# A change to a kernel

A Trainium2 kernel in raw Bass. Each change is traced through the code before it is run; then its result is given, and at the end why.

## The inputs

From the reference program:

~~~python
D_MODEL = 1024
BATCH = 1
SEQ = 512
DEPTH = 2
CHUNK = 64
Q_BLOCK = 128
HEAD_DIM = 64
N_HEADS_DIFF = 4
DIFF_V_DIM = 2 * HEAD_DIM
N_HEADS_SB = 8
N_HEADS_FOX = 8
W_DIFF = N_HEADS_DIFF * DIFF_V_DIM
W_SB = N_HEADS_SB * HEAD_DIM
W_FOX = N_HEADS_FOX * HEAD_DIM
D_MIX = W_DIFF + W_SB + W_FOX
ROT_DIM = HEAD_DIM // 4
ROPE_THETA = 500000.0
NORM_EPS = 1e-6
IN_SPLITS = [W_DIFF, W_DIFF, W_DIFF, W_DIFF,
             W_SB, W_SB, W_SB, W_SB,
             W_FOX, W_FOX, W_FOX, W_FOX,
             N_HEADS_FOX]
D_IN = sum(IN_SPLITS)
GRID_W = 64
CTX_LEN = 256
N_MIXERS = 4
EPS = 1e-6
NEG_INF = -1e30
F32 = jnp.float32
HY_ORDER = 2
HY_SHORT = 3
HY_EMB = 33
HY_FFN = 64
HY_FAST_DECAY = 0.3
HY_SLOW_DECAY = 1.5
HY_TARGET = 1e-2
HY_SHIFT = 0.05
SW_HQ = 16
SW_HKV = 4
SW_REP = SW_HQ // SW_HKV
SW_HD = 64
SW_WINDOW = 128
SW_BLOCK = SW_WINDOW
ROPE_BASE = 10000.0
GD_H = 8
GD_DK = 128
GD_DV = 128
GD_QK = GD_H * GD_DK
GD_V = GD_H * GD_DV
GD_CONV = 3
GD_CHUNK = 64
def setup_inputs(seed=0):
    out = dict(first_inputs(seed))
    for name, value in second_inputs(seed + 1).items():
        if name != "x":
            out[name + "_2"] = value
    return out
def setup_inputs(seed=0):
    import zlib
    import numpy as np
    out = dict(_drawn_inputs(seed))
    spreads = {}
    factors = {'diff_subln': 3.566,
     'ctx_2': 4.753,
     'ada_b_2': 3.944,
     'norm1_w_2': 8.0,
     'norm2_w_2': 39.707,
     'final_norm_w_2': 8.675,
     'hy_b_in_2': 7.938,
     'hy_short_b_2': 7.566,
     'hy_ffn_b1_2': 5.915,
     'hy_ffn_b2_2': 4.331,
     'hy_sin_freq_2': 8.0,
     'hy_b_out_2': 64.0,
     'sw_sink_2': 8.0}
    for name, (base, spread) in spreads.items():
        noise = np.random.default_rng([zlib.crc32(name.encode()), seed]).standard_normal(out[name].shape)
        drawn = base * np.exp(spread * noise) if base else spread * noise
        out[name] = jnp.asarray(drawn.astype(out[name].dtype))
    for name, factor in factors.items():
        out[name] = (out[name] * factor).astype(out[name].dtype)
    return out
~~~

## The kernel

This version passes the check below. Parts that the changes do not touch are left out, as marked.

~~~python
from contextlib import ExitStack
import math
import numpy as np
import concourse.bass as bass
from concourse import mybir
F32 = mybir.dt.float32
BF16 = mybir.dt.bfloat16
ALU = mybir.AluOpType
ACT = mybir.ActivationFunctionType
AX_X = mybir.AxisListType.X
P = 128
D = 1024
KD = D // P
T = 512
TC = 256
# ... lines 16 to 29 left out
    at = 0
# ... lines 31 to 40 left out
def shape_constants():
# ... lines 42 to 49 left out
    rc, rs = np.ones((64, T), np.float32), np.zeros((64, T), np.float32)
# ... lines 51 to 68 left out
    for n, L in (("l", T), ("c", TC)):
        half = L // 2
        even, odd, t, s = 2 * np.arange(half), 2 * np.arange(half) + 1, np.arange(half), np.arange(half + 1)
        turn = lambda f, x: 2 * np.pi * ((x[:, None] * f[None, :]) % (4 * L)) / (4 * L)
# ... lines 73 to 98 left out
    def __init__(self, at=0):
        self.at = at
# ... lines 101 to 108 left out
        self.last = None
        self.phase = 0
        self.loop = None
    def mark(self, sem=None):
        sem = sem or f"{self.name}_step"
        self.counts[sem] = self.counts.get(sem, 0) + 1
        self.last = (self.sems[sem], self.counts[sem])
        return self.sems[sem]
# ... lines 117 to 119 left out
        self.last = None
# ... lines 121 to 132 left out
    first, last = A.sems["_range"]
# ... lines 134 to 137 left out
PHASE_SEMS = ["arrived", "pe_step", "act_step", "dve_step", "pool_step",
              "const_in", "const2_in", "psum_full", "act_out", "dve_out", "squares", "squares_v", "stat", "rstd", "scaled", "h_ready",
              "scores", "maxima", "probs", "weights", "turned", "turned_out", "o_full", "o_out",
              "a_ready", "b_ready", "c_ready", "d_ready", "e_ready", "f_ready", "g_ready",
# ... lines 142 to 148 stand in the diff
        S["phase_open"] = ctx.enter_context(nc.semaphore("phase_open"))
        S["resumed"] = ctx.enter_context(nc.semaphore("resumed"))
        for i in range(WSLOTS + XSLOTS):
# ... lines 152 to 162 left out
        XT_, CT_, HT_, W_ = total.take(KD * T), total.take(KD * TC), total.take(KD * (T + TC)), total.take(WSLOTS * WCH)
        ID_, ON_, GV_, LV_, LS_, MOD_ = (total.take(P), total.take(P), total.take(N_GV), total.take(N_LV),
                                         total.take(DEPTH * N_LV), total.take(2 * 96))
        MISC_ = total.take(96)
        SC_ = total.take(KD * 32)
        IDB_ = total.take(64)
        AR_ = total.at
        AR_END = 53150
        M = ctx.enter_context(nc.sbuf_tensor("mem", [P, AR_END], F32))
        ps = ctx.enter_context(nc.psum_tensor("ps", [P, 8, 512], F32))
        def v(at, *dims, p=P, p0=0):
            n = int(np.prod(dims))
            x = M[p0:p0 + p, at:at + n]
            if len(dims) == 2:
                x = x.rearrange("p (a b) -> p a b", b=dims[1])
            if len(dims) == 3:
                x = x.rearrange("p (a b c) -> p a b c", b=dims[1], c=dims[2])
            return x
        XT, CT, HT = v(XT_, KD, T), v(CT_, KD, TC), v(HT_, KD, T + TC)
        HTL = v(HT_, KD, T)
# ... lines 183 to 189 left out
        IDENT, ONES = v(ID_, P), v(ON_, P)
        MISC = v(MISC_, 96)
# ... lines 192 to 195 left out
        def gv(name, i=0, n=1, p=P):
            at = GV_ + GLOBAL_COLS[name][0] + i
            return M[0:p, at:at + n]
        def lv(name, i=0, n=1, p=P):
            at = LV_ + LAYER_COLS[name][0] + i
            return M[0:p, at:at + n]
# ... lines 202 to 205 left out
        eps_col = MISC[:, 0:1]
        one_col = MISC[:, 1:2]
        mm = nc.tensor.matmul
        tr = nc.tensor.transpose
        act = nc.scalar.activation
        tt, ts, stt = nc.vector.tensor_tensor, nc.vector.tensor_scalar, nc.vector.scalar_tensor_tensor
# ... lines 212 to 267 left out
        for n, s_ in enumerate(PLACE):
# ... lines 269 to 272 left out
        def act_setup(A):
            e = A.e
            loads = [(v(ID_, P), a["k_ident"]), (v(GV_, N_GV), a["k_gvec"]), (v(LS_, DEPTH * N_LV), a["k_lvec"]),
                     (XT, a["x"])]
# ... lines 277 to 280 left out
            act(SC[:, :, 0:2], gv("c", 0, 16).rearrange("p (k s) -> p k s", s=2), ACT.Silu).then_inc(A.mark(), 1)
            for k in range(KD):
                act(SQ[:, k, :], XT[:, k, :], ACT.Square).then_inc(A.mark("squares"), 1)
            end_phase(A)
        def dve_setup(A):
            nc.vector.memset(v(SC_, KD * 32), 0.0).then_inc(A.mark("a_ready"), 1)
            nc.vector.memset(ONES, 1.0).then_inc(A.mark("a_ready"), 1)
            nc.vector.memset(MISC[:, 0:1], EPS).then_inc(A.mark(), 1)
            nc.vector.memset(MISC[:, 1:2], 1.0).then_inc(A.mark(), 1)
            nc.vector.memset(MISC[:, 2:3], 0.0).then_inc(A.mark(), 1)
# ... lines 291 to 313 stand in the diff
        GT_ = hm.take(12 * 512)
        VN_ = hm.take(12 * 512)
# ... lines 316 to 322 left out
        QT, KT, GT = v(QT_, 12, 512), v(KT_, 12, 512), v(GT_, 12, 512)
# ... lines 324 to 329 left out
        HOT = MISC[:, 16:24]
# ... lines 331 to 335 left out
        SMALL = MISC[:, 32:96]
        HK = [(kind, which, t) for kind in range(3) for which in "qkvg" for t in range(4)]
        HWHO = ["act" if w == "g" else "dve" if (w == "v" or t % 2) else "act" for _, w, t in HK]
# ... lines 339 to 346 stand in the diff
                if j >= 4:
                    who = HWHO[j - 4]
                    A.e.wait_ge(S[f"{who}_out"], nth(HWHO, j - 4))
                kind, w, t = HK[j]
                for k in range(KD):
                    if j == 0:
                        A.e.wait_ge(S["h_ready"], k + 1)
                    if w == "v":
                        m = mm(ps[:, j % 4, :], HTL[:, k, t * P:(t + 1) * P], Wc[s][:, k, :],
                               start=(k == 0), stop=(k == KD - 1))
                    else:
                        m = mm(ps[:, j % 4, :], Wc[s][:, k, t * P:(t + 1) * P], HTL[:, k, :],
# ... lines 359 to 362 left out
                if j == 3:
                    A.e.wait_ge(S["const2_in"], 16)
                    for k in range(KD):
                        m = mm(ps[0:8, 7, :], WFF[:, k, :], HTL[:, k, :], start=(k == 0), stop=(k == KD - 1))
# ... lines 367 to 369 left out
                if j == 28:
                    A.e.wait_ge(S["g_ready"], 8)
                    mm(ps[:, 7, 0:2], ONES, SMALL[:, 0:2], start=True, stop=True).then_inc(A.mark("d_ready"), 1)
# ... lines 373 to 392 left out
        def dve_mod_cols(A, l, c):
# ... lines 394 to 397 left out
            tt(dst, MTURN.rearrange("p (a b) -> p a b", b=32)[:, :, 0:2],
               lv("ada_b", 16 * c, 16).unsqueeze(2).to_broadcast([P, 16, 2]), ALU.add).then_inc(A.mark(), 1)
        SQ = v(QT_, KD, 512)
# ... lines 401 to 407 stand in the diff
                             (v(TMP_ + 512, 512), a["k_masks"])):
                e.dma_start(dst, src).then_inc(S["const_in"], 16)
            for j in range(len(HK)):
                if HWHO[j] == "act":
                    A.e.wait_ge(S["psum_full"], j + 1)
                    fn = {"g": ACT.Silu}.get(HK[j][1], ACT.Copy)
                    act(hyb_dest(j), ps[:, j % 4, :], fn, scale=0.125 if HK[j][1] == "q" else 1.0)\
                        .then_inc(A.mark("act_out"), 1)
                if j == 35:
                    A.e.wait_ge(S["d_ready"], 1)
                    act(SMALL[:, 2:4], ps[:, 7, 0:2], ACT.Exp).then_inc(A.mark("a_ready"), 1)
                if j == 11:
                    FT = SMALLROW
                    A.e.wait_ge(S["b_ready"], 1)
                    act(FT[1], FT[1], ACT.Exp, scale=-1.0).then_inc(A.mark(), 1)
                    A.e.wait_ge(*A.last)
                    act(FT[1], FT[1], ACT.Ln, bias=MISC[0:8, 1:2]).then_inc(A.mark("c_ready"), 1)
            A.e.wait_ge(S["const_in"], 48)
            end_phase(A)
        def dve_forget_arguments(A):
            FT = SMALLROW
            A.e.wait_ge(S["f_ready"], 1)
            ts(FT[0], ps[0:8, 7, :], lv("f_bias", p=8), None, ALU.add).then_inc(A.mark(), 1)
# ... lines 431 to 456 left out
            nc.vector.tensor_copy(BIAS[64:72], FT[0]).then_inc(A.mark(), 1)
        SMALLROW = [v(TMP_, 512, p=8), v(TMP_ + 512, 512, p=8)]
# ... lines 459 to 467 stand in the diff
            tt(SMALL[:, 1:2], lv("lam_vec", 2), lv("lam_vec", 3), ALU.mult).then_inc(A.mark(), 1)
            tt(SMALL[:, 8:9], lv("subln"), lv("one_minus"), ALU.mult).then_inc(A.mark(), 1)
# ... lines 470 to 486 left out
            tt(SMALL[:, 4:5], SMALL[:, 3:4], SMALL[:, 2:3], ALU.subtract).then_inc(A.mark(), 1)
            A.e.wait_ge(*A.last)
            tt(SMALL[:, 5:6], SMALL[:, 4:5], lv("lam_init"), ALU.subtract).then_inc(A.mark(), 1)
            end_phase(A)
        def rope_tile(r):
            return (QT, KT)[r // 4][:, r % 4, :]
# ... lines 493 to 520 left out
        def pe_attn(A):
            for s in range(len(UN) + LAG):
# ... lines 523 to 538 left out
                if s >= LAG:
# ... lines 540 to 546 left out
                    for c in range(1 if kind == 0 else 2):
                        bank = 4 + (u % 2 if kind == 0 else c)
# ... lines 549 to 568 left out
        def act_attn(A):
            mxn = 0
            for s in range(len(UN) + LAG):
                if s < len(UN):
# ... lines 573 to 578 left out
                    if kind == 1:
                        A.e.wait_ge(S["scores"], s + 1)
                        act(pset[:, :, 512 - kw:512], ps[:, b0:b0 + 2, 0:kw], ACT.Sigmoid, scale=-1.0).then_inc(A.mark("probs"), 1)
                    else:
                        mxn += 1
                        A.e.wait_ge(S["maxima"], mxn)
                        for c in range(2):
                            at = 2 * (s % 4) + c
                            act(pset[:, c, 0:kw], ps[:, b0 + c, 0:kw], ACT.Exp, bias=SMALL[:, 16 + at:17 + at],
                                accum_out=SMALL[:, 32 + at:33 + at]).then_inc(A.mark("probs" if c else None), 1)
# ... lines 589 to 600 left out
        def dve_attn(A):
            def evac_o(hh):
                kind, pair = HEADS[hh]
                A.e.wait_ge(S["o_full"], hh + 1)
                if kind == 0:
                    nc.vector.tensor_copy(QT[:, pair, :], ps[:, 6 + hh % 2, :]).then_inc(A.mark("o_out"), 1)
# ... lines 607 to 612 left out
            for s in range(len(UN) + LAG + 1):
# ... lines 614 to 621 left out
                if 1 <= s <= len(UN):
# ... lines 623 to 626 left out
                    sums = SMALL[:, 32 + 2 * (u % 4):34 + 2 * (u % 4)]
# ... lines 628 to 637 left out
                    else:
                        p0, p1 = pset[:, 0, 0:kw], pset[:, 1, 0:kw]
                        nc.vector.reciprocal(inv, sums).then_inc(A.mark(), 1)
                        A.e.wait_ge(*A.last)
                        if kind == 0:
                            tt(inv[:, 1:2], inv[:, 1:2], SMALL[:, 5:6], ALU.mult).then_inc(A.mark(), 1)
# ... lines 644 to 646 left out
                            stt(p0, p0, inv[:, 0:1], p1, ALU.mult, ALU.add).then_inc(A.mark("weights"), 1)
# ... lines 648 to 650 left out
                if s >= LAG + 2 and (s - LAG - 2) % NQ == 0 and (s - LAG - 2) // NQ >= 1:
                    evac_o((s - LAG - 2) // NQ - 1)
            evac_o(len(HEADS) - 1)
# ... lines 654 to 674 stand in the diff
                            st.done(A)
                        if b >= 2:
                            pe_post_stat(A, b - 2)
                if n < 2:
# ... lines 679 to 729 stand in the diff
                A.e.wait_ge(*scaled)
            tt(XT[:, KD - 1, :], XT[:, KD - 1, :], YS[:, KD - 1, :], ALU.add).then_inc(A.mark("b_ready"), 1)
            end_phase(A)
        def side(n):
            return (T, XT, HTL) if n == 0 else (TC, CT, v(HT_ + KD * T, KD, TC))
        def act_mod_norm(A, n, sq, rs, layer, which, turn, bank=7):
            L, X, H = side(n)
            act_norm(A, X, sq, rs, L, bank, turn)
# ... lines 738 to 752 stand in the diff
        KS_, HE_, H2_, HR_ = ym.take(4096), ym.take(4096), ym.take(513), ym.take(513)
        W3_, FB_ = ym.take(512), ym.take(512)
        assert ym.at <= AR_END, ym.at
# ... lines 756 to 760 left out
        class Hy:
            def __init__(s, n):
                s.n = n
# ... lines 764 to 769 stand in the diff
                s.INV = v(INV_, 4, s.ne * (s.H + 1)).rearrange("p a (f t) -> p a f t", t=s.H + 1)
                s.ALT = v(ALT_, s.H + 1, p=1)
                s.HE = v(HE_, 4, s.ne * 512).rearrange("p a (t n) -> p a t n", n=512)
                s.H2, s.HR = v(H2_, L + 1), v(HR_, L + 1)
                other = (HT_, HT_ + 2048)[n]
                s.KS = [v(KS_, 4 * s.ne, 512), v(other, 4 * s.ne, 512)]
                s.Q_ = (HT_ + KD * T, HT_)[n]
                s.Q = v(s.Q_, 4, 512)
                s.FOLD = v(s.Q_, 8, s.H).rearrange("p (a b) t -> p a b t", a=2)
                s.UT = [v(KS_ + i * 516, L + 2) for i in range(2)]
# ... lines 780 to 792 left out
        def pe_filter(A, y, j, m, bank):
# ... lines 794 to 799 left out
        def dve_filter(A, y, n, j, done, bank, biased=None):
            w = window_slot(A.e, y, n, j)
            for m in range(4):
                A.e.wait_ge(S["filter_full"], done + m + 1)
                tt(y.HE[:, m, j, :], ps[:, bank + m, :], w[:, m, :], ALU.mult).then_inc(A.mark("filter_used"), 1)
# ... lines 805 to 823 left out
        def act_hy_a(A, y):
            e = A.e
            L = y.L
            pairs = [(v(FWD_, 4 * y.ne * y.H), a[f"k_fwd_{y.tag}"]), (v(INV_, 4 * y.ne * (y.H + 1)), a[f"k_inv_{y.tag}"]),
# ... lines 828 to 832 left out
            act_mod_norm(A, y.n, v(KS_, KD, L), v(y.Q_, L), 0, 0, 1)
            for r in range(2):
                A.e.wait_ge(S["b_ready"], r + 1)
                act(v(H2_, L, p=(64, P)[r]), v(y.Q_, L, p=(64, P)[r]), ACT.Sin).then_inc(A.mark("c_ready"), 1)
            for j in range(24):
# ... lines 838 to 842 left out
                act(y.UT[j % 2][:, 1:L + 1], ps[:, j % 4, 0:L], ACT.Identity, bias=gv("hy_b_in", j)).then_inc(A.mark("act_out"), 1)
                if j == 3:
                    A.e.wait_ge(S["e_ready"], 2)
                    load_filter_out(e, S["const_in"], 0)
            A.e.wait_ge(S["const_in"], 16 * 9)
# ... lines 848 to 854 stand in the diff
            for j in range(24):
                if j % 4 == 0:
# ... lines 857 to 859 left out
                for k in range(KD):
                    if j == 0:
                        A.e.wait_ge(S["h_ready"], k + 1)
                    m = mm(ps[:, j % 4, 0:L], Wc[s][:, k, (j % 4) * P:(j % 4 + 1) * P], H[:, k, :],
# ... lines 864 to 886 left out
        PI2_HI = 6.28125
        PI2_LO = TWO_PI - PI2_HI
# ... lines 889 to 895 stand in the diff
                x, n = v(y.Q_, L, p=rows), v(y.Q_ + 512, L, p=rows)
                src = ps[0:rows, 6 - r, 0:L]
                ts(x, src, gv("ffn_b1" if r == 0 else "ffn_b2", p=rows), gv("freq", r, p=rows), ALU.add, ALU.mult).then_inc(A.mark(), 1)
# ... lines 899 to 903 left out
                stt(x, n, -PI2_HI, x, ALU.mult, ALU.add).then_inc(A.mark(), 1)
                A.e.wait_ge(*A.last)
                stt(x, n, -PI2_LO, x, ALU.mult, ALU.add).then_inc(A.mark(), 1)
# ... lines 907 to 912 left out
            A.e.wait_ge(S["stat"], 1)
# ... lines 914 to 916 left out
            for j in range(24):
                u, o = y.UT[j % 2], y.U3[:, j, :]
                A.e.wait_ge(S["act_out"], j + 1)
                ts(o, u[:, 1:L + 1], gv("hy_sw", 24 + j), gv("hy_sb", j), ALU.mult, ALU.add).then_inc(A.mark(), 1)
                A.e.wait_ge(*A.last)
                stt(o, u[:, 0:L], gv("hy_sw", j), o, ALU.mult, ALU.add).then_inc(A.mark(), 1)
                A.e.wait_ge(*A.last)
                stt(o, u[:, 2:L + 2], gv("hy_sw", 48 + j), o, ALU.mult, ALU.add).then_inc(A.mark("dve_out"), 1)
# ... lines 925 to 931 left out
        def pe_hy_b(A, y, st):
# ... lines 933 to 955 left out
            def turn(n):
# ... lines 957 to 980 left out
            def inverse(n):
                KS = y.KS[n % 2]
                for b in range(4):
                    bank = 4 + 2 * (b % 2)
                    cols = slice(b * P, (b + 1) * P)
                    sums = [ps[:, bank, 0:y.H + 1], ps[:, bank + 1, 0:y.H + 1]]
# ... lines 987 to 1012 left out
        def act_hy_b(A, y):
            ne = y.ne
            load_filter_out(A.e, S["filter_in"], 1)
            for n in range(-1, LAST + 1):
                if n < LAST:
# ... lines 1018 to 1020 left out
                    for i in range(4 * ne):
                        A.e.wait_ge(S["psum_full"], 4 * ne * (n + 1) + i + 1)
                        act(KS[:, i, :], ps[:, i % 4, :], ACT.Copy,
                            scale=gv("dft_" + y.tag, 0 if i in (0, 2 * ne) else 1)).then_inc(A.mark("act_out"), 1)
# ... lines 1025 to 1040 left out
        def dve_hy_b(A, y):
            ne, L, H = y.ne, y.L, y.H
            def products(n):
# ... lines 1044 to 1046 left out
                for i in range(2 * ne):
                    A.e.wait_ge(S["c_ready"], 2 * ne * n + i + 1)
                    bank = 4 + 2 * (i % 2)
# ... lines 1050 to 1065 left out
            def fold(n):
                c = UNITS[n][0]
                for b in range(4):
                    u = y.U3[:, 4 * c + b, :]
                    tt(y.FOLD[:, 0, b, :], u[:, 0:H], u[:, H:L][:, ::-1], ALU.add).then_inc(A.mark(), 1)
# ... lines 1071 to 1076 left out
            def gate(n, b):
# ... lines 1078 to 1081 left out
                tt(z[:, 0:H], pa[:, 1:H + 1], pb[:, 1:H + 1], ALU.add).then_inc(A.mark(), 1)
                tt(z[:, H:L][:, ::-1], pa[:, 0:H], pb[:, 0:H], ALU.subtract).then_inc(A.mark("o_out"), 1)
# ... lines 1084 to 1115 left out
        def dve_proj_out(A, n, tmp, layer, bias):
            L, X, _ = side(n)
            for b in range(KD):
                A.e.wait_ge(S["psum_full"], b + 1)
                g = mod(layer, 2, b, n)
                if bias:
                    ts(tmp, ps[:, b, 0:L], gv(bias, b), g, ALU.add, ALU.mult).then_inc(A.mark(), 1)
                    A.e.wait_ge(*A.last)
                    tt(X[:, b, :], X[:, b, :], tmp, ALU.add).then_inc(A.mark(), 1)
                    A.e.wait_ge(*A.last)
                else:
                    stt(X[:, b, :], ps[:, b, 0:L], g, X[:, b, :], ALU.mult, ALU.add).then_inc(A.mark(), 1)
# ... lines 1128 to 1145 left out
        class Moe:
# ... lines 1147 to 1207 left out
            def bank_user(s, n):
                for m in range(n - 1, -1, -1):
                    if s.banks[m] == s.banks[n]:
                        return m
                return None
        def act_moe_a(A, m_):
            e = A.e
            e.dma_start(m_.IO, a["k_iota"]).then_inc(S["const_in"], 16)
            e.dma_start(m_.RTR, a["moe_router_2"][m_.layer].rearrange("(k p) n -> p k n", p=P)).then_inc(S["const_in"], 16)
            for z, n in enumerate(m_.sides):
                L = side(n)[0]
                if z:
                    A.e.wait_ge(S["stat"], z)
                act_mod_norm(A, n, m_.SQ(L), m_.RS(L), m_.layer, 3, z + 1)
            for z, n in enumerate(m_.sides):
# ... lines 1223 to 1225 left out
            for z, n in enumerate(m_.sides):
                L, _, t0 = m_.side(n)[0:3]
                A.e.wait_ge(S["maxima"], z + 1)
                for t in range(L // P):
                    act(m_.AFF[:, t0 + t, :], ps[:, 6 - z, (t0 + t) * 16:(t0 + t + 1) * 16], ACT.Exp,
                               bias=MISC[:, 48 + t0 + t:49 + t0 + t], accum_out=MISC[:, 56 + t0 + t:57 + t0 + t]).then_inc(A.mark(), 1)
# ... lines 1232 to 1241 stand in the diff
                t0 = m_.side(n)[2]
                for k in range(KD):
                    A.e.wait_ge(S["h_ready"], z * KD + k + 1)
                    m = mm(ps[0:16, 4 + z, 0:L], m_.RTR[:, k, :], H[:, k, :], start=(k == 0), stop=(k == KD - 1))
                m.then_inc(A.mark("psum_full"), 1)
            for z, n in enumerate(m_.sides):
                L, _, _ = side(n)
# ... lines 1249 to 1254 left out
            end_phase(A)
        def dve_moe_a(A, m_):
            for z, n in enumerate(m_.sides):
# ... lines 1258 to 1264 stand in the diff
                A.e.wait_ge(S["scores"], z + 1)
                nc.vector.tensor_reduce(MISC[:, 48 + t0:48 + t0 + nt],
                                               ps[:, 6 - z, t0 * 16:(t0 + nt) * 16].rearrange("p (t x) -> p t x", x=16),
                                               AX_X, ALU.max, negate=True).then_inc(A.mark("maxima"), 1)
                A.e.wait_ge(S["probs"], z + 1)
                inv = MISC[:, 64 + t0:64 + t0 + nt]
                nc.vector.reciprocal(inv, MISC[:, 56 + t0:56 + t0 + nt]).then_inc(A.mark(), 1)
# ... lines 1272 to 1275 left out
        SM = lambda i, n=1: MISC[0:16, 72 + i:72 + i + n]
        def pe_moe_b(A, m_):
            for z, n in enumerate(m_.sides):
# ... lines 1279 to 1283 left out
            for z, n in enumerate(m_.sides):
                H = side(n)[2]
# ... lines 1286 to 1315 left out
        def dve_moe_b(A, m_):
            for z, n in enumerate(m_.sides):
# ... lines 1318 to 1338 left out
                stt(eq, ce, SM(9), eq, ALU.is_le, ALU.mult).then_inc(A.mark(), 1)
# ... lines 1340 to 1359 left out
        def pe_aux(A, m_, spot):
            for n in m_.spots.get(spot, ()):
                kind, i, j = m_.jobs[n]
                bank = m_.banks[n]
                _, _, _, HN, SEL = m_.side(0)
                _, _, _, HNC, SELC = m_.side(1)
# ... lines 1366 to 1378 left out
                elif kind == "g":
                    A.e.wait_ge(S["sel_scaled"], i // 2 + 1)
                    for t in range(4):
                        m = tr(ps[:, bank, t * P:(t + 1) * P], SEL[:, t, i * P:(i + 1) * P], IDENT)
                elif kind == "gc":
                    A.e.wait_ge(S["sel_scaled"], i + 1)
# ... lines 1385 to 1396 left out
                m.then_inc(A.mark("aux_full"), 1)
        def act_aux(A, m_, spot):
            for n in m_.spots.get(spot, ()):
# ... lines 1400 to 1402 left out
                bank = m_.banks[n]
                A.e.wait_ge(S["aux_full"], n + 1)
                if kind == "x":
                    for d in range(2):
                        ins = act(m_.XS[i % 2][:, 2 * j + d, :, 0:CAP_L],
                                  ps[:, bank, 256 * d:256 * d + 256].rearrange("p (e s) -> p e s", s=CAP_L), ACT.Copy)
                        ins.then_inc(A.mark("aux_act" if d else None), 1)
                elif kind == "xc":
                    for d in range(2):
                        ins = act(m_.XS[i % 2][:, 2 * j + d, :, CAP_L:],
                                  ps[:, bank, P * d:P * d + P].rearrange("p (e s) -> p e s", s=CAP_C), ACT.Copy)
                        ins.then_inc(A.mark("aux_act" if d else None), 1)
                elif kind == "g":
                    act(m_.G[i % 2], ps[:, bank, :], ACT.Copy).then_inc(A.mark("aux_act"), 1)
                else:
                    act(m_.GC[i % 2], ps[:, bank, 0:256], ACT.Copy).then_inc(A.mark("aux_act"), 1)
        def dve_aux(A, m_, spot):
            for n in m_.spots.get(spot, ()):
# ... lines 1421 to 1423 left out
                bank = m_.banks[n]
                A.e.wait_ge(S["aux_full"], n + 1)
                A.e.wait_ge(*A.last)
                if kind == "y":
                    stt(XT[:, j, :], ps[:, bank, :], mod(m_.layer, 5, j, 0), XT[:, j, :], ALU.mult, ALU.add)\
                        .then_inc(A.mark("aux_dve"), 1)
                else:
                    for d in range(2):
                        k = 2 * j + d
                        stt(CT[:, k, :], ps[:, bank, 256 * d:256 * d + 256], mod(m_.layer, 5, k, 1), CT[:, k, :], ALU.mult, ALU.add)\
                            .then_inc(A.mark("aux_dve" if d else None), 1)
# ... lines 1435 to 1581 left out
        def dve_moe_d(A, m_):
# ... lines 1583 to 1595 left out
            def scale(group):
                A.e.wait_ge(S["aux_full"], gathered(m_, group) + 1)
                for n in m_.sides:
                    L, cap, t0, _, SEL = m_.side(n)
                    lo = group * GROUP
                    for t in range(L // P):
# ... lines 1602 to 1604 left out
                        tt(x, x, g, ALU.mult).then_inc(A.mark("sel_scaled" if last else None), 1)
# ... lines 1606 to 1636 left out
        AX_, AP_, MK_, RT2_ = wm.take(1024), wm.take(P), wm.take(512), wm.take(1024)
# ... lines 1638 to 1644 left out
        SQW = lambda L: v(PT_, KD, L)
        SWT = [("q", 0, t) for t in range(8)] + [("k", n, t) for n in (0, 1) for t in range(2)] + \
              [("v", 0, t) for t in range(4)] + [("v", 1, t) for t in range(2)]
        def act_sw_a(A):
# ... lines 1649 to 1652 left out
            for n in (0, 1):
                L = side(n)[0]
                if n:
                    A.e.wait_ge(S["stat"], n)
                act_mod_norm(A, n, SQW(L), v(RT2_ + 512 * n, L), 1, 0, n + 1, bank=7 - n)
            for j, (w, n, t) in enumerate(SWT):
# ... lines 1659 to 1661 left out
                for i, (dst, src, sc) in enumerate(sw_dests(j)):
                    last = i == len(sw_dests(j)) - 1
                    act(dst, src, ACT.Copy, scale=sc).then_inc(A.mark("act_out" if last else None), 1)
            A.e.wait_ge(S["const_in"], 48)
            end_phase(A)
        def sw_dests(j):
            w, n, t = SWT[j]
            L = (T, TC)[n]
            b = ps[:, j % 4, :]
            if w == "q":
                return [(QS[:, t, :], b, 0.125)]
            if w == "v":
                return [(VS[:, (2 + t) if n == 0 else t, :], b[:, 0:256], 1.0)]
# ... lines 1675 to 1682 stand in the diff
                    s = st.get()
                if j >= 4:
                    A.e.wait_ge(S["act_out" if j % 2 == 0 else "dve_out"], (j - 4) // 2 + 1)
                if n == 1:
                    A.e.wait_ge(S["h_ready"], 2 * KD)
                for k in range(KD):
                    if j == 0:
                        A.e.wait_ge(S["h_ready"], k + 1)
                    if w == "v":
                        m = mm(ps[:, j % 4, 0:256], H[:, k, t * P:(t + 1) * P], Wc[s][:, k, 256:512],
                               start=(k == 0), stop=(k == KD - 1))
                    else:
                        c = t % 4
                        m = mm(ps[:, j % 4, 0:L], Wc[s][:, k, c * P:(c + 1) * P], H[:, k, :],
                               start=(k == 0), stop=(k == KD - 1))
                    if k == 0 and j in (4, 8):
# ... lines 1699 to 1705 stand in the diff
                    st.next()
            st.done(A)
            end_phase(A)
        def dve_sw_a(A):
            for n in (0, 1):
# ... lines 1711 to 1717 stand in the diff
            for j in range(len(SWT)):
                if j % 2:
                    A.e.wait_ge(S["psum_full"], j + 1)
                    for i, (dst, src, sc) in enumerate(sw_dests(j)):
# ... lines 1722 to 1726 left out
        SW_ROPE = [QS[:, t, :] for t in range(8)] + [K2[:, g, TC:TC + T] for g in range(4)]
# ... lines 1728 to 1735 left out
        def dve_sw_rope(A, r):
            x = SW_ROPE[r]
            r2 = v(RT2_ + 512 * (r % 2), 512)
# ... lines 1739 to 1793 left out
        def pe_sw_pv(A, w):
# ... lines 1795 to 1798 left out
            for j in range(5):
                for h in range(2):
                    g, i, _ = SU[4 * w + 2 * h]
                    blocks = [0, 1] + [2 + kb for kb in window(i)]
# ... lines 1803 to 1806 left out
        def act_sw_c(A):
            for s in range(len(SU) + SLAG):
                if s < len(SU):
# ... lines 1810 to 1815 left out
                    for c in range(2):
                        act(PW[s % 3][:, c, 0:wd], ps[:, 2 * c:2 * c + 2, :].rearrange("p a n -> p (a n)")[:, 0:wd], ACT.Exp,
                            bias=MISC[:, 32 + at + c:33 + at + c], accum_out=MISC[:, 40 + at + c:41 + at + c]).then_inc(A.mark(), 1)
                    act(MISC[:, 48 + at:50 + at], MISC[:, 48 + at:50 + at], ACT.Exp).then_inc(A.mark("probs"), 1)
# ... lines 1820 to 1829 left out
        def dve_sw_c(A):
# ... lines 1831 to 1838 left out
            for s in range(len(SU) + SLAG):
                if s < len(SU):
# ... lines 1841 to 1850 left out
                    tt(MISC[:, 48 + at:50 + at], nm, sink, ALU.subtract).then_inc(A.mark("maxima"), 1)
                if 1 <= s <= len(SU):
# ... lines 1853 to 1857 left out
                    tt(sm, sm, MISC[:, 48 + at:50 + at], ALU.add).then_inc(A.mark(), 1)
                    A.e.wait_ge(*A.last)
                    nc.vector.reciprocal(sm, sm).then_inc(A.mark(), 1)
# ... lines 1861 to 1878 left out
        def act_final(A):
            act_norm(A, XT, v(AR_, KD, T), v(AR_ + 4096, T), T, 7, 1)
            for k in range(0, KD, 2):
                A.e.wait_ge(S["a_ready"], k + 2)
                A.e.dma_start(out[:, k:k + 2, :], HTL[:, k:k + 2, :]).then_inc(S["stored"], 16)
# ... lines 1884 to 1892 stand in the diff
        def _(sp):
            st = Stream(sp)
            def experts(layer):
                for e in range(N_EXP):
                    for c in range(12):
                        st.load(a["moe_w"][layer, e, c])
# ... lines 1899 to 1923 left out
        def _(e):
# ... lines 1925 to 1947 left out
            moe(MOES[0])
            pe_sw_a(A, st)
# ... lines 1950 to 1956 stand in the diff
            def moe(m_):
                act_moe_a(A, m_)
# ... lines 1959 to 2070 left out
    for at, (x, y, cx, cy) in enumerate(((g, u, 0, 0), (g, u, 1, 1), (d, d, 0, 1))):
# ... lines 2072 to 2108 left out
~~~

## The check

Each version is built for the chip and then run in the instruction-level simulator with its race detector on. The run must end, and the outputs must be finite and agree with the reference within bounds. A version can fail by a data race, a semaphore race, a deadlock, NaN or inf, wrong values, a read of memory that it has not written, or a refusal by the build. The simulator fills memory that was never written with NaN and refuses most reads of bytes that still belong to an earlier tile. The race detector takes semaphore waits and drains, with what follows from them, as order. Queue order serves between TensorE's matmuls and transposes, except in the row-tile case below; on another engine it does not order a compute instruction's write after an earlier compute instruction's read, whatever the distance. It also counts as data races, when nothing orders them, two engines on one PSUM bank and 32-partition quadrant, reads included; two matmuls from different row tiles of one tiling mode into one bank and quadrant; and two Pool instructions in which different Q7 cores both read or both write the same 16 partitions, the cores being counted from each operand's start partition. A wait on an engine's compute instruction covers its earlier compute instructions. Most reads of SBUF or PSUM bytes last written under another tensor's name are refused, padding included.

## Change 1, to the kernel above

~~~diff
--- before.py
+++ after.py
@@ -142,7 +142,7 @@
               "ctx_full", "ctx_out", "ctx_turned", "ctx_silu", "ctx_hidden", "ctx_o_full", "ctx_o_out",
               "i_ready", "j_ready", "k_ready", "m_ready", "n_ready",
               "filter_in", "filter_full", "filter_used", "filter_folded", "data_folded", "product_read", "copied",
-              "aux_full", "aux_act", "aux_dve", "sel_scaled"]
+              "aux_full", "aux_act", "aux_dve", "sel_scaled", "inverted", "spread"]
 def build(nc, a, out):
     with ExitStack() as ctx:
         S = {}
@@ -291,23 +291,47 @@
             A.e.wait_ge(S["const_in"], 64)
             nc.vector.tensor_copy(IDB, IDENT).then_inc(A.mark(), 1)
             end_phase(A)
+        def act_root(A, roots, sums, n):
+            act(roots, sums, ACT.Sqrt, bias=eps_col, scale=1.0 / n).then_inc(A.mark("rstd"), 1)
+        def act_load_root(A):
+            act(MISC[:, 4:5], MISC[:, 1:2], ACT.Sqrt).then_inc(A.mark(), 1)
         def act_norm(A, src, sq, rs, n, bank, turn):
             for k in range(0, KD, 2):
                 act(sq[:, k, :], src[:, k, :], ACT.Square).then_inc(A.mark("squares"), 1)
+            act_load_root(A)
             A.e.wait_ge(S["stat"], turn)
-            act(rs, ps[:, bank, 0:n], ACT.Sqrt, bias=eps_col, scale=1.0 / D).then_inc(A.mark("rstd"), 1)
+            act_root(A, rs[:, 0:P], ps[:, bank, 0:P], D)
         def dve_squares(A, src, sq):
             for k in range(1, KD, 2):
                 tt(sq[:, k, :], src[:, k, :], src[:, k, :], ALU.mult).then_inc(A.mark("squares_v"), 1)
-        def pe_norm(A, sq, n, bank, turn):
+        def pe_sums(bank, x, start, stop, at=0):
+            groups = x.shape[-1] // P
+            rows = P // groups
+            for g in range(groups):
+                m = mm(ps[rows * g:rows * g + rows, bank, at:at + P], ONES[:, 0:rows], x[:, g * P:(g + 1) * P],
+                       start=start, stop=stop)
+            return m
+        def pe_spread(A, rs, n, banks, at=0):
+            rows = P // (n // P)
+            for g, bank in enumerate(banks):
+                m = mm(ps[:, bank, at:at + P], ONES[rows * g:rows * g + 1, :], rs[rows * g:rows * g + 1, 0:P],
+                       start=True, stop=True)
+            m.then_inc(A.mark("spread"), 1)
+        def spread(banks, at=0):
+            return ps[:, banks[0]:banks[-1] + 1, at:at + P]
+        def blocks(x):
+            return x.rearrange("p (g t) -> p g t", t=P)
+        def pe_norm(A, sq, rs, n, bank, turn, banks=None):
             for k in range(KD):
                 A.e.wait_ge(S["squares_v" if k % 2 else "squares"], (turn - 1) * 4 + k // 2 + 1)
-                m = mm(ps[:, bank, 0:n], ONES, sq[:, k, :], start=(k == 0), stop=(k == KD - 1))
+                m = pe_sums(bank, sq[:, k, :], k == 0, k == KD - 1)
             m.then_inc(A.mark("stat"), 1)
-        def dve_recip(A, rs, turn):
+            if banks:
+                A.e.wait_ge(S["inverted"], turn)
+                pe_spread(A, rs, n, banks)
+        def dve_invert(A, rs, turn):
             A.e.wait_ge(S["rstd"], turn)
-            nc.vector.reciprocal(rs, rs).then_inc(A.mark(), 1)
-            A.e.wait_ge(*A.last)
+            nc.vector.reciprocal(rs[:, 0:P], rs[:, 0:P]).then_inc(A.mark("inverted"), 1)
         hm = Map(AR_)
         QT_ = hm.take(12 * 512)
         KT_ = hm.take(12 * 512)
@@ -339,8 +363,10 @@
         def hyb_dest(j):
             kind, w, t = HK[j]
             return {"q": QT, "k": KT, "g": GT, "v": VN}[w][:, kind * 4 + t, :]
+        NORM_BANKS = (3, 4, 5, 6)
         def pe_hyb_proj(A, st):
-            A.e.wait_ge(S["rstd"], 1)
+            A.e.wait_ge(S["inverted"], 1)
+            pe_spread(A, RS, T, NORM_BANKS)
             for j in range(len(HK)):
                 if j % 4 == 0:
                     s = st.get()
@@ -401,7 +427,7 @@
         RS = v(TMP_, 512)
         def act_hyb_proj(A, l):
             e = A.e
-            act(RS, ps[:, 7, :], ACT.Sqrt, bias=eps_col, scale=1.0 / D).then_inc(A.mark("rstd"), 1)
+            act_root(A, RS[:, 0:P], ps[:, 7, 0:P], D)
             wff = a["w_ff"][bass.ds(l, 1)].rearrange("o p n -> (o p) n")
             e.dma_start(v(WFF_, KD * 8), wff).then_inc(S["const2_in"], 16)
             for dst, src in ((v(CT_, 1024), a["k_rope"][:, 0:1024]), (PERM, a["k_rope"][:, 1024:1152]),
@@ -459,9 +485,10 @@
         def dve_hyb_proj(A, l):
             LSV = v(LS_, DEPTH, N_LV)
             nc.vector.tensor_copy(v(LV_, N_LV), LSV[:, bass.ds(l, 1), :].rearrange("p o n -> p (o n)")).then_inc(A.mark(), 1)
-            dve_recip(A, RS, 1)
+            dve_invert(A, RS, 1)
+            A.e.wait_ge(S["spread"], 1)
             for k in range(KD):
-                stt(HTL[:, k, :], XT[:, k, :], lv("g_pre", k), RS, ALU.mult, ALU.mult).then_inc(A.mark("h_ready"), 1)
+                stt(blocks(HTL[:, k, :]), blocks(XT[:, k, :]), lv("g_pre", k), spread(NORM_BANKS), ALU.mult, ALU.mult).then_inc(A.mark("h_ready"), 1)
             A.e.wait_ge(S["const_in"], 48)
             nc.vector.tensor_copy(half_words(MASK_, 4 * P), v(TMP_ + 512, 512)).then_inc(A.mark(), 1)
             tt(SMALL[:, 0:1], lv("lam_vec", 0), lv("lam_vec", 1), ALU.mult).then_inc(A.mark(), 1)
@@ -654,21 +681,25 @@
             end_phase(A)
         OUT_ORDER = (1, 2, 0)
         def pe_hyb_out(A, st):
-            for h in range(4):
-                A.e.wait_ge(S["squares"], h + 1)
-                mm(ps[:, h, :], ONES, SQS[:, h, :], start=True, stop=True).then_inc(A.mark("stat"), 1)
             for n, c in enumerate(OUT_ORDER):
                 s = st.get()
                 for b in ((4, 5, 6, 7, 0, 1, 2, 3) if n == 0 else range(KD)):
-                    if n == 0 and b < 4:
-                        A.e.wait_ge(S["rstd"], b + 1)
+                    if n == 0 and b == 0:
+                        A.e.wait_ge(S["h_ready"], 4)
                     for k in range(4):
-                        if b == 0 and n == 2:
-                            A.e.wait_ge(S["h_ready"], k + 1)
                         m = mm(ps[:, b, :], Wr[s][:, k, b * P:(b + 1) * P], GT[:, 4 * c + k, :],
                                start=(n == 0 and k == 0), stop=(n == 2 and k == 3))
                         if b == 0 and k == 0 and n:
                             m.then_inc(S["w_used"], 2)
+                    if n == 0 and b == 4:
+                        for h in range(4):
+                            A.e.wait_ge(S["squares"], h + 1)
+                            m = pe_sums(0, SQS[:, h, :], True, True, at=h * P)
+                        m.then_inc(A.mark("stat"), 1)
+                    if n == 0 and b in (6, 7):
+                        for h in (0, 1) if b == 6 else (2, 3):
+                            A.e.wait_ge(S["inverted"], h + 1)
+                            pe_spread(A, RSH[:, h, :], T, HEAD_BANKS, at=h * P)
                     if n == 2:
                         m.then_inc(A.mark("psum_full"), 1)
                         if b == KD - 1:
@@ -679,51 +710,61 @@
                     st.next()
             pe_post_stat(A, KD - 2)
             pe_post_stat(A, KD - 1)
+            A.e.wait_ge(S["inverted"], 5)
+            pe_spread(A, RS, T, POST_BANKS)
             pe_next_stat(A, 4 + KD)
             end_phase(A)
+        HEAD_BANKS = (0, 1, 2, 3)
+        POST_BANKS = (1, 2, 3, 4)
         def pe_post_stat(A, k):
             if k == 0:
                 A.e.wait_ge(S["a_ready"], 1)
             A.e.wait_ge(S["squares"], 4 + k + 1)
-            m = mm(ps[:, 0, :], ONES, SQY[:, k, :], start=(k == 0), stop=(k == KD - 1))
+            m = pe_sums(0, SQY[:, k, :], k == 0, k == KD - 1)
             if k == KD - 1:
                 m.then_inc(A.mark("stat"), 1)
         def pe_next_stat(A, first):
             for k in range(KD):
                 A.e.wait_ge(S["squares"], first + k + 1)
-                m = mm(ps[:, 7, :], ONES, SQ[:, k, :], start=(k == 0), stop=(k == KD - 1))
+                m = pe_sums(7, SQ[:, k, :], k == 0, k == KD - 1)
             m.then_inc(A.mark(), 1)
         SQS = v(QT_ + 2048, 4, 512)
-        RSH = v(QT_ + 4096, 4, 512)
+        RSH = v(QT_ + 4096, 4, P)
         YS = v(HT_, KD, 512)
         SQY = v(QT_, KD, 512)
         def act_hyb_out(A):
             for h in range(4):
                 act(SQS[:, h, :], QT[:, h, :], ACT.Square).then_inc(A.mark("squares"), 1)
-            for h in range(4):
-                A.e.wait_ge(S["stat"], h + 1)
-                act(RSH[:, h, :], ps[:, h, :], ACT.Sqrt, bias=eps_col, scale=1.0 / P).then_inc(A.mark("rstd"), 1)
+            act_load_root(A)
+            A.e.wait_ge(S["stat"], 1)
+            act_root(A, RSH.rearrange("p h t -> p (h t)"), ps[:, 0, :], P)
             for b in range(KD):
                 A.e.wait_ge(S["psum_full"], b + 1)
                 act(SQY[:, b, :], ps[:, b, :], ACT.Square).then_inc(A.mark("squares"), 1)
-            A.e.wait_ge(S["stat"], 5)
-            act(RS, ps[:, 0, :], ACT.Sqrt, bias=eps_col, scale=1.0 / D).then_inc(A.mark("rstd"), 1)
+            act_load_root(A)
+            A.e.wait_ge(S["stat"], 2)
+            act_root(A, RS[:, 0:P], ps[:, 0, 0:P], D)
             for k in range(KD):
                 A.e.wait_ge(S["b_ready"], k + 1)
                 act(SQ[:, k, :], XT[:, k, :], ACT.Square).then_inc(A.mark("squares"), 1)
             end_phase(A)
         def dve_hyb_out(A):
             for h in range(4):
-                dve_recip(A, RSH[:, h, :], h + 1)
-                stt(QT[:, h, :], QT[:, h, :], SMALL[:, 8:9], RSH[:, h, :], ALU.mult, ALU.mult).then_inc(A.mark(), 1)
+                dve_invert(A, RSH[:, h, :], 1)
+            A.e.wait_ge(S["spread"], 4)
+            for h in range(4):
+                q = blocks(QT[:, h, :])
+                stt(q, q, SMALL[:, 8:9], spread(HEAD_BANKS, h * P), ALU.mult, ALU.mult).then_inc(A.mark(), 1)
                 A.e.wait_ge(*A.last)
                 tt(GT[:, h, :], GT[:, h, :], QT[:, h, :], ALU.mult).then_inc(A.mark("h_ready"), 1)
             for b in range(KD):
                 A.e.wait_ge(S["squares"], 4 + b + 1)
                 nc.vector.tensor_copy(YS[:, b, :], ps[:, b, :]).then_inc(A.mark("a_ready"), 1)
-            dve_recip(A, RS, 5)
+            dve_invert(A, RS, 2)
+            A.e.wait_ge(S["spread"], 5)
             for k in range(KD):
-                stt(YS[:, k, :], YS[:, k, :], lv("g_post", k), RS, ALU.mult, ALU.mult).then_inc(A.mark(), 1)
+                stt(blocks(YS[:, k, :]), blocks(YS[:, k, :]), lv("g_post", k), spread(POST_BANKS), ALU.mult, ALU.mult)\
+                    .then_inc(A.mark(), 1)
                 scaled = A.last
                 if k:
                     tt(XT[:, k - 1, :], XT[:, k - 1, :], YS[:, k - 1, :], ALU.add).then_inc(A.mark("b_ready"), 1)
@@ -738,15 +779,17 @@
             for k in range(KD):
                 A.e.wait_ge(S["scaled"], (turn - 1) * KD + k + 1)
                 act(H[:, k, :], H[:, k, :], ACT.Identity, bias=mod(layer, which, k, n)).then_inc(A.mark("h_ready"), 1)
-        def dve_mod_norm(A, n, sq, rs, layer, which, norm, turn):
+        def dve_mod_norm(A, n, sq, rs, layer, which, norm, turn, banks):
             L, X, H = side(n)
             sc = v(MOD_ + layer * 96, 48, 2)[:, (which + 1) * KD:(which + 2) * KD, n]
             g = MISC[:, 40:48]
             dve_squares(A, X, sq)
             stt(g, sc, 1.0, gv(norm, layer * KD, KD), ALU.add, ALU.mult).then_inc(A.mark(), 1)
-            dve_recip(A, rs, turn)
+            dve_invert(A, rs, turn)
+            A.e.wait_ge(S["spread"], turn)
             for k in range(KD):
-                stt(H[:, k, :], X[:, k, :], g[:, k:k + 1], rs, ALU.mult, ALU.mult).then_inc(A.mark("scaled"), 1)
+                stt(blocks(H[:, k, :]), blocks(X[:, k, :]), g[:, k:k + 1], spread(banks), ALU.mult, ALU.mult)\
+                    .then_inc(A.mark("scaled"), 1)
             A.e.wait_ge(*A.last)
         ym = Map(AR_)
         U3_, FWD_, INV_, ALT_ = ym.take(24 * 512), ym.take(4 * 2 * 256), ym.take(4 * 2 * 257), ym.take(257)
@@ -764,6 +807,7 @@
                 s.L = L = (T, TC)[n]
                 s.H = L // 2
                 s.tag = "lc"[n]
+                s.norm_banks = ((2, 3, 4, 5), (2, 3))[n]
                 s.ne = L // P // 2
                 s.U3 = v(U3_, 24, L)
                 s.FWD = v(FWD_, 4, s.ne * s.H).rearrange("p a (t f) -> p a t f", f=s.H)
@@ -848,7 +892,7 @@
             end_phase(A)
         def pe_hy_a(A, y, st):
             L = y.L
-            pe_norm(A, v(KS_, KD, L), L, 7, 1)
+            pe_norm(A, v(KS_, KD, L), v(y.Q_, L), L, 7, 1, y.norm_banks)
             A.e.wait_ge(S["const_in"], 16 * 6)
             mm(ps[0:64, 6, 0:L], v(FB_, 64, p=33), v(HR_, L, p=33), start=True, stop=True).then_inc(A.mark("e_ready"), 1)
             _, _, H = side(y.n)
@@ -889,7 +933,7 @@
         PI_IN = 3.1415925
         def dve_hy_a(A, y):
             L = y.L
-            dve_mod_norm(A, y.n, v(KS_, KD, L), v(y.Q_, L), 0, 0, "norm1", 1)
+            dve_mod_norm(A, y.n, v(KS_, KD, L), v(y.Q_, L), 0, 0, "norm1", 1, y.norm_banks)
             for r in range(2):
                 A.e.wait_ge(S["e_ready"], r + 1)
                 rows = (64, P)[r]
@@ -1232,10 +1276,11 @@
                 act(MISC[:, 4:5], MISC[:, 2:3], ACT.Copy).then_inc(A.mark("probs"), 1)
             A.e.wait_ge(S["const_in"], 32)
             end_phase(A)
+        GATE_BANKS = ((0, 1, 2, 3), (6, 7))
         def pe_moe_a(A, m_):
             for z, n in enumerate(m_.sides):
                 L, _, H = side(n)
-                pe_norm(A, m_.SQ(L), L, 7, z + 1)
+                pe_norm(A, m_.SQ(L), m_.RS(L), L, 7, z + 1, GATE_BANKS[z])
             A.e.wait_ge(S["const_in"], 32)
             for z, n in enumerate(m_.sides):
                 L, _, H = side(n)
@@ -1258,7 +1303,7 @@
                 L = side(n)[0]
                 if z:
                     A.e.wait_ge(S["stat"], z)
-                dve_mod_norm(A, n, m_.SQ(L), m_.RS(L), m_.layer, 3, "norm2", z + 1)
+                dve_mod_norm(A, n, m_.SQ(L), m_.RS(L), m_.layer, 3, "norm2", z + 1, GATE_BANKS[z])
             for z, n in enumerate(m_.sides):
                 L, _, t0 = m_.side(n)[0:3]
                 nt = L // P
@@ -1675,8 +1720,9 @@
             lo = TC if n == 0 else 0
             return [(K2[r:r + 64, 2 * t + s, lo:lo + L], ps[64 * s:64 * s + 64, j % 4, 0:L], 1.0)
                     for s in range(2) for r in (0, 64)]
+        SW_BANKS = ((2, 3, 4, 5), (6, 7))
         def pe_sw_a(A, st):
-            pe_norm(A, SQW(T), T, 7, 1)
+            pe_norm(A, SQW(T), v(RT2_, T), T, 7, 1, SW_BANKS[0])
             for j, (w, n, t) in enumerate(SWT):
                 L, _, H = side(n)
                 if j in (0, 4, 8):
@@ -1699,7 +1745,10 @@
                         m.then_inc(S["w_used"], 2)
                 m.then_inc(A.mark("psum_full"), 1)
                 if j == 1:
-                    pe_norm(A, SQW(TC), TC, 6, 2)
+                    pe_norm(A, SQW(TC), v(RT2_ + 512, TC), TC, 6, 2)
+                if j == 2:
+                    A.e.wait_ge(S["inverted"], 2)
+                    pe_spread(A, v(RT2_ + 512, TC), TC, SW_BANKS[1])
                 for x in roped(j):
                     pe_sw_rope(A, x)
                 if j in (3, 7):
@@ -1711,7 +1760,7 @@
                 L = side(n)[0]
                 if n:
                     A.e.wait_ge(S["stat"], n)
-                dve_mod_norm(A, n, SQW(L), v(RT2_ + 512 * n, L), 1, 0, "norm1", n + 1)
+                dve_mod_norm(A, n, SQW(L), v(RT2_ + 512 * n, L), 1, 0, "norm1", n + 1, SW_BANKS[n])
             A.e.wait_ge(S["const_in"], 48)
             nc.vector.tensor_copy(half_words(MK_, 4 * P), v(OS_, 512)).then_inc(A.mark(), 1)
             ts(MISC[:, 80:96], gv("sink", 0, 16), -1.0, None, ALU.mult).then_inc(A.mark(), 1)
@@ -1884,9 +1933,10 @@
             A.e.wait_ge(S["stored"], 16 * KD // 2)
         def dve_final(A):
             dve_squares(A, XT, v(AR_, KD, T))
-            dve_recip(A, v(AR_ + 4096, T), 1)
+            dve_invert(A, v(AR_ + 4096, T), 1)
+            A.e.wait_ge(S["spread"], 1)
             for k in range(KD):
-                stt(HTL[:, k, :], XT[:, k, :], gv("final", k), v(AR_ + 4096, T), ALU.mult, ALU.mult)\
+                stt(blocks(HTL[:, k, :]), blocks(XT[:, k, :]), gv("final", k), spread((0, 1, 2, 3)), ALU.mult, ALU.mult)\
                     .then_inc(A.mark("a_ready"), 1)
         MOES = [Moe(0), Moe(1)]
         @block.sync
@@ -1950,7 +2000,7 @@
             pe_sw_c(A)
             pe_proj_out(A, st, OS, T)
             moe(MOES[1])
-            pe_norm(A, v(AR_, KD, T), T, 7, 1)
+            pe_norm(A, v(AR_, KD, T), v(AR_ + 4096, T), T, 7, 1, (0, 1, 2, 3))
         @block.scalar
         def _(e):
             A = Engine(e, "act", S)
~~~

### Trace

1. The hunks in order.
- PHASE_SEMS gains `inverted` and `spread`.
- Helpers: `act_root`, `act_load_root` (writes MISC column 4), `pe_sums`, `pe_spread`, `spread`, `blocks`, a new `pe_norm`; `dve_invert` replaces `dve_recip`.
- Hybrid projection: spread to banks 3-6; ACT root on 128 columns; DVE scales from PSUM.
- Hybrid output: head sums in bank 0, head spread in banks 0-3, post spread in banks 1-4, RSH 4x128, stat and rstd recounted, an `h_ready` wait moved.
- `dve_mod_norm` takes banks. Hyena gets (2,3,4,5) or (2,3); MoE gets (0..3) and (6,7); SW gets (2..5) and (6,7), the second spread at j==2; final gets 0..3.

2. `pe_sums` shapes. For 512 columns: groups 4, rows 32, outputs at partitions 0, 32, 64, 96, each `ONES[:, 0:32]` against 128 columns. For 256: groups 2, rows 64, at 0 and 64. All 128 partitions of `at:at+P` are written, so `act_root` reads no unwritten byte. Does one group's start spoil another's sum? The Trainium skill's PSUM page says a first matmul clears bits over the bank on the quadrants it writes. The groups own different quadrants, so the eight-step sums hold. The head sums share bank 0 across h, but each is start and stop at once, so nothing accumulates.

3. `pe_spread`. K=1, M=128, operands both at partition 32g (or 64g), output at partition 0, bank number g of the list. The skill's TensorE page puts row tiles at 0/32/64/96, so 96 is legal. Could two row tiles meet in one bank and quadrant? `enumerate(banks)` gives each g its own bank, and the repeats for h in hybrid output keep g in that bank, so no. Row 32g holds the value for column block g, and `spread` returns four banks of 128 columns in block order, matching `blocks`.

4. Operands on DVE. Each new `stt` has one PSUM tensor, one SBUF tensor and a `[P,1]` scalar, giving [P,4,128] or [P,2,128]. One PSUM tensor is allowed. The old `dve_recip` waited `*A.last`, which also covered earlier DVE writes: `g` in MISC 40:48, the LV copy, the YS copies. Is that order lost? DVE now waits `spread`; PE issued it after `inverted`, whose DVE instruction follows those writes. A wait covers earlier instructions, so the order survives.

5. Hybrid projection. ACT root reads bank 7 and marks rstd 1; DVE inverts (inverted 1); PE spreads (spread 1); DVE does eight `stt`, h_ready 1..8. At j=0 PE waits h_ready up to 8 before the loop reaches j=3, which writes bank 3. No DVE read of banks 3-6 is left. Bank 7 is rewritten at j=3, after inverted 1. `SMALLROW[0]` overlaps RS, which PE now reads; DVE writes it only after `f_ready`, a later PE mark, so the read is over. For the first layer, the setup's writer of bank 7 is left out.

6. Hybrid output, n=0. b=4: four squares waits, sums to bank 0, stat 1. ACT waits stat 1, reads all 512 columns into RSH, rstd 1. DVE inverts four times, inverted 1..4. b=6 waits 1, 2 and spreads h=0,1; b=7 waits 3, 4 and spreads h=2,3: spread 4. Does the spread overwrite bank 0 under ACT? inverted 1 implies rstd 1, so the read is done. DVE waits spread 4, so PE writes none of banks 0-3 while it reads. b=0 waits h_ready 4 before matmuls reuse bank 0; the same wait covers n=2's GT 0..3, so the removed per-k waits lose nothing.

7. Hybrid output, tail. `pe_post_stat(0)` still waits a_ready 1 and squares 5. The last k marks stat 2; ACT rstd 2; DVE's fifth inversion follows the eight YS copies, so inverted 5 shows banks 1-4 free of DVE, and squares 12 frees them of ACT. Spread becomes 5, as DVE awaits. SQY covers QT_ to +4096, RSH begins at +4096, so no overlap.

8. `act_load_root` twice on column 4. Are the writes ordered? In hybrid output the second follows `psum_full` 8; PE passed squares 5, later than the first write, before marking it. In MoE and SW the second side's ACT work follows `scaled`, which follows rstd, later than the first. Its source, column 1, is set in setup. The seen users of column 4 are ACT.

9. Hyena. Spread into 2-5 (or 2,3), DVE scales, ACT marks h_ready. Bank 5 is reused for the second filter layer, which consumes the sine made after `b_ready` 1, later on DVE than all scaling. Projection at j=0 waits for eight h_ready. rs at `y.Q_` is overwritten by DVE after `e_ready` 1, a PE mark after the spread's read.

10. MoE. z=0: stat 1, inverted 1, spread 1 in banks 0-3. z=1: sums in bank 7 after inverted 1, so ACT's first read is over; then inverted 2, spread 2 in 6,7. If RS is one buffer for both sides, ACT rewrites it after stat 2, past PE's spread of side 0. The score bank 6 comes after h_ready 16, hence after DVE's reads of 6 and 7. PE's wait for inverted 1 holds up nothing that ACT or DVE needs to reach inverted 1.

11. SW. Turn 1: banks 2-5, freed by h_ready 8 at j=0. Turn 2: sums in bank 6 at j=1, spread to 6,7 at j=2 after inverted 2. Deadlock question: ACT evacuates j=0 only after `act_mod_norm` of side 1, which now needs spread 2. PE first demands evacuation in the printed loop at j=4, past j=2. A `roped(1)` that waited on an evacuation would block, but `roped` is left out, so no fault is shown. DVE rope writes to RT2 follow its own wait on spread 2.

12. Final. Bank 7 sums, banks 0-3 spread, DVE waits spread 1; stores wait `a_ready` as before.

13. Weighing: no printed line yields a race, bad value or refusal. The riskiest new access is the head spread into bank 0 over its own sums, closed by `A.e.wait_ge(S["inverted"], h + 1)`. The residual risks are the unprinted `roped`, setup sums and builder limits on 32-wide tiles. A pass is forecast.

Verdict before the run: it passes the check (chance of passing: 80 in 100).

### Result

The version passed the check. It also gave the right result on a Trainium2 chip.

## Why change 1 passed

A near version failed with a data race:

~~~text
PsumBankConflict: PSUM bank conflict (core 0): DVE READ(ps) and the earlier PE WRITE(ps) both use PSUM bank 0, partitions 0-31, and nothing orders them: the earlier instruction is PE instruction #1078 and engine DVE is only synchronized with PE instructions through #1069.
Prior Instruction I-2693 :  PE Matmult wait:S[inverted]>=3 out=[dt.float32@ps_set+256:[[4096, 128], [1, 128]]] in=[dt.float32@mem_set+30218:[[53150, 1], [1, 128]], dt.float32@mem_set+24704:[[53150, 1], [1, 128]]] start_tensor_calc=True stop_tensor_calc=True tile_size=(32, 128) tile_position=(0, 0) 
[cut]
~~~

From that version to this one:

~~~diff
--- before.py
+++ after.py
@@ -752,6 +752,6 @@
             for h in range(4):
                 dve_invert(A, RSH[:, h, :], 1)
+            A.e.wait_ge(S["spread"], 4)
             for h in range(4):
-                A.e.wait_ge(S["spread"], h + 1)
                 q = blocks(QT[:, h, :])
                 stt(q, q, SMALL[:, 8:9], spread(HEAD_BANKS, h * P), ALU.mult, ALU.mult).then_inc(A.mark(), 1)
~~~

The place most easily broken is the head normalisation in `dve_hyb_out`. All four heads share banks 0-3: `pe_spread(A, RSH[:, h, :], T, HEAD_BANKS, at=h * P)` writes head h into columns h*128 to h*128+127 of each bank. Different columns do not separate engines: by the check's rule and the Trainium skill's PSUM page, TensorE writing and VectorE reading one bank and 32-partition quadrant collide whatever the address. As TensorE's later spreads here do not wait for VectorE's reads, VectorE must therefore read nothing from these banks until the last head's spread has landed.

`A.e.wait_ge(S["spread"], 4)` before the loop does that. `spread` is marked once per head, by the last of four matmuls, so 4 covers all sixteen.

The near version waited `h + 1` inside the loop. After spread 1, VectorE reads banks 0-3 for head 0 while TensorE may still write heads 1 to 3. The message shows this: the PE write waits `S[inverted]>=3`, so it is head 2's spread, at offset 256 of bank 0, tile position (0, 0), and DVE is synchronised only through an earlier PE instruction. The reading DVE instruction is not printed; likely it is the `stt` of head 1 or head 0.

After the scaling, `A.e.wait_ge(S["h_ready"], 4)` keeps the matmuls for b=0 to 3 off these banks.

The trace in hindsight. The forecast was right. Step 6 decided it: "DVE waits spread 4, so PE writes none of banks 0-3 while it reads" is exactly what the near version lost. Step 13, though, named as riskiest the spread "over its own sums, closed by" the `inverted` wait; that guards ACT's read of bank 0. The access that broke nearby was DVE's read against later heads' spreads, closed by `A.e.wait_ge(S["spread"], 4)`.

The pass settles for the simulator the doubts on left-out lines: `roped(1)` in step 11, the setup sums of bank 7 in step 5, and the builder's acceptance of these tiles in step 13. Step 10 rested on an "If" about `m_.RS`, whose definition is left out. Step 3 looked only at the repeats for h: the post spread puts g in bank g + 1, so banks 1-3 do receive different row tiles from the two spreads, and `A.e.wait_ge(S["h_ready"], 4)`, which follows VectorE's wait on spread 4, already orders them. The right result on the chip is reported separately.

To carry over. When several producers' results are packed into different columns of the same PSUM banks, check that the reader on another engine waits for the last write to those banks, or that the later writes wait for its read, since a per-slice wait alone leaves later slices' writes colliding in the same bank and quadrant.
